# A change to a kernel

A Trainium2 kernel in raw Bass. Each change is traced through the code before it is run; then its result is given, and at the end why.

## The inputs

From the reference program:

~~~python
D_MODEL = 1024
BATCH = 1
SEQ = 256
DEPTH = 2
DEC_BATCH = 8
DEC_SEQ = 8
PAST_LEN = 2048
PAGE_SIZE = 128
N_EVEN = (DEPTH + 1) // 2
N_ODD = DEPTH // 2
NORM_EPS = 1e-6
MLA_HEADS = 8
MLA_NOPE = 64
MLA_ROPE = 32
MLA_V = 64
MLA_Q_RANK = 384
MLA_KV_RANK = 256
MLA_LAT = MLA_KV_RANK + MLA_ROPE
MLA_SCALE = (MLA_NOPE + MLA_ROPE) ** -0.5
ROPE_THETA = 10000.0
Q_BLOCK = 128
RWKV_HEADS = 8
RWKV_HEAD = 64
RWKV_DIM = RWKV_HEADS * RWKV_HEAD
RWKV_W_LORA = 64
RWKV_A_LORA = 64
RWKV_G_LORA = 128
RWKV_PROJ = 3 * RWKV_DIM + RWKV_W_LORA + RWKV_A_LORA + RWKV_G_LORA
RWKV_SPLITS = [RWKV_DIM, 2 * RWKV_DIM, 3 * RWKV_DIM, 3 * RWKV_DIM + RWKV_W_LORA, 3 * RWKV_DIM + RWKV_W_LORA + RWKV_A_LORA]
RWKV_LN_EPS = 64e-5
EVEN_IN = MLA_Q_RANK + MLA_LAT + RWKV_PROJ
EVEN_MIX = MLA_HEADS * MLA_V + RWKV_DIM
GLA_HEADS = 4
GLA_DK = 128
GLA_DV = 256
GLA_KDIM = GLA_HEADS * GLA_DK
GLA_VDIM = GLA_HEADS * GLA_DV
GLA_GATE_RANK = 16
GLA_GATE_NORM = 16.0
GLA_CHUNK = 64
D_FF = 2816
~~~

The reference program's inputs, by name, type and shape:

~~~text
x_prompt: float32 [1, 256, 1024]
x_sample: float32 [8, 8, 1024]
cache_mla: float32 [1, 160, 128, 288]
state_rwkv: float32 [1, 8, 8, 64, 64]
state_rwkv_shift: float32 [1, 8, 1792]
state_gla: float32 [1, 8, 4, 128, 256]
page_table: int32 [8, 16]
norm_mix_even: float32 [1, 1024]
norm_ffn_even: float32 [1, 1024]
w_in_even: float32 [1, 1024, 2464]
mla_q_norm: float32 [1, 384]
mla_kv_norm: float32 [1, 256]
mla_w_uq: float32 [1, 384, 768]
mla_w_uk: float32 [1, 256, 8, 64]
mla_w_uv: float32 [1, 256, 8, 64]
rwkv_mu: float32 [1, 1792]
rwkv_w0: float32 [1, 512]
rwkv_w2: float32 [1, 64, 512]
rwkv_a0: float32 [1, 512]
rwkv_a2: float32 [1, 64, 512]
rwkv_g2: float32 [1, 128, 512]
rwkv_k_k: float32 [1, 8, 64]
rwkv_k_a: float32 [1, 8, 64]
rwkv_r_k: float32 [1, 8, 64]
rwkv_ln_g: float32 [1, 8, 64]
rwkv_ln_b: float32 [1, 8, 64]
w_out_even: float32 [1, 1024, 1024]
ffn_w_gu_even: float32 [1, 1024, 5632]
ffn_w_down_even: float32 [1, 2816, 1024]
norm_mix_odd: float32 [1, 1024]
norm_ffn_odd: float32 [1, 1024]
w_in_odd: float32 [1, 1024, 3088]
gla_a2: float32 [1, 16, 512]
gla_ab: float32 [1, 512]
gla_norm: float32 [1, 4, 256]
w_out_odd: float32 [1, 1024, 1024]
moe_router: float32 [1, 1024, 8]
moe_w_gu: float32 [1, 8, 1024, 7168]
moe_w_down: float32 [1, 8, 3584, 1024]
final_norm: float32 [1024]
~~~

## The kernel

This version passes the check below. Parts that the changes do not touch are left out, as marked.

~~~python
from contextlib import ExitStack
import numpy as np
import concourse.bass as bass
from concourse import mybir
F32 = mybir.dt.float32
F32R = mybir.dt.float32r
I32 = mybir.dt.int32
ALU = mybir.AluOpType
ACT = mybir.ActivationFunctionType
AX_X = mybir.AxisListType.X
P = 128
D = 1024
DC = D // P
SEQ, NB, DS = 256, 8, 8
TOK = SEQ + NB * DS
TILES = [(0, P), (P, P), (2 * P, NB * DS)]
PAST, PAGE = 2048, 128
NPAGE = PAST // PAGE
H = 8
NOPE, ROPE, VD = 64, 32, 64
QR, KVR = 384, 256
LAT = KVR + ROPE
# ... lines 23 to 32 left out
DFF, DFE = 2816, 3584
# ... lines 34 to 105 left out
    cols, at, parts = {}, 0, []
# ... lines 107 to 114 left out
        self.sem, self.n = sem, 0
def done(eng, ins, sig):
    ins.then_inc(sig.sem, 1)
    sig.n += 1
    eng.wait_ge(sig.sem, sig.n)
    return sig.n
def model(nc, A, O):
# ... lines 122 to 124 left out
    def sem(name):
        names[0] += 1
        layer_sems.append(nc.alloc_semaphore(f"{name}_{names[0]}"))
        return layer_sems[-1]
# ... lines 129 to 137 left out
    def sbuf(scope, name, shape, dt=F32):
        names[0] += 1
        return scope.enter_context(nc.sbuf_tensor(f"{name}_{names[0]}", shape, dt))
    with ctx:
        CC, _ = constants()
        consts = sbuf(ctx, "consts", [P, sum(n for _, n in CC.values())])
        def C(name, rows=P, lo=0, hi=None):
# ... lines 145 to 182 left out
        at, r_ = 0, []
# ... lines 184 to 206 left out
        def store(eng, dst, src):
            eng.dma_start(dst, src).then_inc(stored.sem, 16)
            stored.n += 16
        def load(eng, dst, src, sig):
            eng.dma_start(dst, src).then_inc(sig.sem, 16)
# ... lines 212 to 239 left out
        def rms_steps(name, src, chunks, gain, dst, width, eps=EPS, bank=7, scratch=None):
# ... lines 241 to 265 left out
        def projection(name, w_dram, pieces, outs, src, norm=None):
            NS, NSP, NBK = 4, 3, 8
            with ExitStack() as st:
# ... lines 269 to 273 left out
                landed = [sem(f"{name}_landed{i}") for i in range(NS)]
# ... lines 275 to 280 left out
                def shape(n):
                    _, _, width, tile, _, _ = outs[n]
                    return ps[n % NBK][0:width, 0:TOK] if tile is None else ps[n % NBK][0:TILES[tile][1], 0:width]
                def take(eng, which, pieces_from, pieces_to):
                    for n, (piece, _, _, _, who, fn) in enumerate(outs):
                        if who == which and pieces_from <= piece < pieces_to:
                            eng.wait_ge(full, n + 1)
                            fn(eng, shape(n)).then_inc(taken[who], 1)
                with nc.Block() as block:
                    @block.sync
                    def _(sp):
                        w = w_dram.rearrange("(c p) n -> p c n", p=P)
                        for i, (at, n) in enumerate(pieces):
                            if i >= NS:
                                sp.wait_ge(split, i - NS + 1)
                            sp.dma_start(view(ring, i % NS, i), w[:, :, at:at + n]).then_inc(landed[i % NS], 16)
                    @block.scalar
                    def _(s):
                        if norm:
                            norm[2](s)
                        for i in range(len(pieces)):
                            if i >= NSP:
                                s.wait_ge(full, sum(o[0] <= i - NSP for o in outs))
                            s.wait_ge(landed[i % NS], 16 * (i // NS + 1))
# ... lines 305 to 341 left out
        with ExitStack() as ev:
# ... lines 343 to 348 left out
            with ExitStack() as ml:
# ... lines 350 to 353 left out
                table = sbuf(ml, "page_table", [1, NB * NPAGE], I32)
# ... lines 355 to 359 left out
                with ExitStack() as st:
                    NS, NSP, NBK = 4, 3, 6
# ... lines 362 to 374 left out
                    landed = [sem(f"proj_landed{i}") for i in range(NS)]
# ... lines 376 to 387 left out
                    with nc.Block() as block:
                        @block.sync
                        def _(sp):
                            w = A["w_in_even"][0].rearrange("(c p) n -> p c n", p=P)
                            def load_piece(i):
# ... lines 393 to 395 left out
                                sp.dma_start(piece_view(ring, i % NS, i), w[:, :, at:at + n]).then_inc(landed[i % NS], 16)
                            sp.dma_start(consts[:, 0:257], A["consts"][:, 0:257]).then_inc(ident_in, 16)
                            for t in range(2):
                                sp.dma_start(xtok[t], A["x_prompt"][0, t * P:(t + 1) * P, :]).then_inc(x_in[t], 16)
                            sp.dma_start(xtok[2][0:64, :], A["x_sample"].rearrange("b t d -> (b t) d")).then_inc(x_in[2], 16)
# ... lines 401 to 416 left out
                        def _(t):
                            t.wait_ge(ident_in, 16)
                            for g in range(6):
                                i, half = g // 2, g % 2
# ... lines 421 to 457 left out
                        def _(s):
# ... lines 459 to 463 left out
                            for g in range(0, 6, 2):
                                s.wait_ge(turned, g + 1)
                                i, half = g // 2, g % 2
# ... lines 467 to 471 left out
                            def split_hi(i):
                                if i >= NSP:
                                    s.wait_ge(full, sum(o[0] <= i - NSP for o in outs))
                                s.wait_ge(landed[i % NS], 16 * (i // NS + 1))
# ... lines 476 to 484 left out
                            for i in range(1, len(pieces)):
# ... lines 486 to 489 left out
                                if i == ROOT2_AT:
                                    s.wait_ge(sum2_full, 1)
                                    s.activation(rsq, ps[6][:, 0:TOK], ACT.Sqrt, bias=C("eps"), scale=1.0 / QR)
                                    s.activation(rskv, ps[7][:, 0:TOK], ACT.Sqrt, bias=C("eps"), scale=1.0 / KVR).then_inc(rt2_ready, 1)
                        @block.vector
                        def _(v):
                            for g in range(1, 6, 2):
                                v.wait_ge(turned, g + 1)
                                i, half = g // 2, g % 2
                                r = TILES[i][1]
                                v.tensor_copy(xT[:, 4 * half:4 * half + 4, TILES[i][0]:TILES[i][0] + r],
# ... lines 501 to 512 left out
                            def take(piece):
                                for n, (p_, _, width, dst) in enumerate(outs):
                                    if p_ == piece:
                                        v.wait_ge(full, n + 1)
                                        ins = v.tensor_tensor(dst, ps[n % NBK][0:width, 0:TOK], rstd[0:width, :], ALU.mult)
# ... lines 518 to 528 left out
                            for i in range(2, len(pieces)):
# ... lines 530 to 535 left out
                                for at, rs, dst, chunks, g in ((RSQ_AT, rsq, qcT, 3, "mla_q_norm"), (RSKV_AT, rskv, latT, 2, "mla_kv_norm")):
                                    if i == at:
                                        v.wait_ge(rt2_ready, 1)
                                        dv(v, v.reciprocal(rs, rs))
                                        for k in range(chunks):
                                            v.scalar_tensor_tensor(out=dst[:, k, :], in0=dst[:, k, :], scalar=V(g, k), in1=rs, op0=ALU.mult, op1=ALU.mult)
                            take(len(pieces) - 2)
                            take(len(pieces) - 1)
# ... lines 544 to 549 stand in the diff
                pgR = flat_hT[:, 2 * CB * NQ:2 * CB * NQ + 2 * NPAGE * ROPE].rearrange("p (b n r) -> p b n r", b=2, n=NPAGE)
                olS = mixT[:, 4:8, :].rearrange("p c t -> p (c t)")[:, 0:2 * H * 64].rearrange("p (c h q) -> p c h q", c=2, h=H)
                qsl = [qcT[:, :, :].rearrange("p c t -> p (c t)")[:, 0:512].rearrange("p (b q) -> p b q", b=NB), qhigh[:, :, :]]
                q_dram = nc.dram_tensor("q_rows_dram", [CB, 32, NB * NQ], F32).ap()
                q_in, q_in_pool = [sem(f"q_in_{x}") for x in ("first", "second")], [sem(f"q_in_pool_{x}") for x in ("even", "odd")]
# ... lines 555 to 587 stand in the diff
                         l_full, l_act, l_dve, lk_full, lk_ready, qp_ready) = (sem(x) for x in (
                             "ukt_full", "ukt_ready", "nope_full", "nope_ready", "rope_full", "rope_act", "rope_dve", "krope_full",
                             "krope_ready", "rot_full", "rot_free", "rot_cos", "qlat_full", "qlat_act", "qlat_dve", "latk_full", "latk_ready", "qp_ready"))
# ... lines 591 to 594 left out
                        top = sbuf(st, "prompt_max", [P, H, 2])
                        ntop = sbuf(st, "prompt_bias", [P, H, 2])
                        tot = sbuf(st, "prompt_sum", [P, H, 2])
                        inv = sbuf(st, "prompt_inv", [P, H, 2])
                        q_rope = sbuf(st, "q_rope", [ROPE, NB, NQ])
                        shifted = sbuf(st, "shifted", [P, TOK])
                        (p_score, p_top, p_exp, p_prob, p_turn, p_col, p_val, p_ol, p_uv, p_mix, q_turned, q_low, q_stored, table_ready, last_taken) = (
                            sem(x) for x in ("p_score", "p_top", "p_exp", "p_prob", "p_turn", "p_col", "p_val", "p_ol", "p_uv", "p_mix",
                                             "q_turned", "q_compact", "q_stored", "table_ready", "last_cols_taken"))
                        STEPS = H + 4
                        with nc.Block() as block:
                            @block.sync
# ... lines 607 to 613 stand in the diff
                                sp.wait_ge(q_low, 2)
                                for c in range(2):
                                    sp.dma_start(q_dram[4 * c:4 * c + 4].rearrange("c r q -> (c r) q"), qsl[c].rearrange("p b q -> p (b q)")).then_inc(q_stored, 16)
                                sp.wait_ge(q_turned, 2)
                                sp.dma_start(q_dram[CB - 1], q_rope[:, :, :].rearrange("p b q -> p (b q)")).then_inc(q_stored, 16)
# ... lines 619 to 624 stand in the diff
                                g.wait_ge(r_dve, 1)
                                po(g, g.tensor_tensor(qpT[:, :, :], qpe, C("cos").rearrange("p (o t) -> p o t", o=1).to_broadcast([P, 2, TOK]), ALU.mult))
                                g.wait_ge(rot_free, 2)
                                po(g, g.tensor_tensor(qpT[:, :, :], qpT[:, :, :], qsw, ALU.add))
                                g.sem_inc(qp_ready, 1)
                                g.wait_ge(l_act, H)
                                g.wait_ge(l_dve, H)
                                for c in range(2):
                                    g.tensor_copy(qsl[c].rearrange("p b (h t) -> p b h t", h=H),
                                                  qlT[:, c, :, SEQ:TOK].rearrange("p h (b t) -> p b h t", b=NB)).then_inc(q_low, 1)
# ... lines 635 to 644 left out
                            def _(t):
# ... lines 646 to 650 left out
                                for pr in range(4):
                                    for c in range(2):
                                        mm = t.transpose(ps[4 + pr // 2][:, (pr % 2) * KVR + c * P:(pr % 2) * KVR + (c + 1) * P],
# ... lines 654 to 662 left out
                                for i in range(2 * H):
# ... lines 664 to 668 left out
                                    t.matmul(ps[i % 4][:, 0:TOK], ukT[(h % 2) * 64:(h % 2) * 64 + 64, h // 2, c * P:(c + 1) * P],
                                             qnT[(h % 2) * 64:(h % 2) * 64 + 64, h // 2, :], start=True, stop=True).then_inc(l_full, 1)
# ... lines 671 to 676 left out
                                    if i == 11:
                                        t.wait_ge(kro_ready, 1)
                                        t.wait_ge(rot_free, 2)
                                        for i_, (lo, r) in enumerate(TILES):
                                            for c_ in range(2):
                                                t.transpose(ps[4 + i_][0:r, c_ * P:(c_ + 1) * P], latT[:, c_, lo:lo + r], C("ident"))
                                            t.transpose(ps[4 + i_][0:r, KVR:LAT], kroT[0:ROPE, lo:lo + r], C("ident", ROPE, 0, ROPE)).then_inc(lk_full, 1)
                                def scores(h):
                                    if h >= 3:
                                        t.wait_ge(p_exp, h - 2)
                                    for q0, k1, at in ((0, P, 0), (P, SEQ, P)):
                                        for c in range(3):
                                            rows = slice(ROPE * (h % 4), ROPE * (h % 4) + ROPE)
                                            if c < 2:
                                                t.matmul(ps[h % 3][:, at:at + k1], qlT[:, c, h, q0:q0 + P], latT[:, c, 0:k1], start=(c == 0), stop=False)
# ... lines 692 to 694 left out
                                    mm.then_inc(p_score, 1)
# ... lines 696 to 723 left out
                                t.wait_ge(l_act, H)
                                t.wait_ge(l_dve, H)
# ... lines 726 to 742 left out
                            def _(s):
                                for i in range(4):
                                    s.wait_ge(n_full, i + 1)
                                    s.activation(qnT[:, i, :], ps[i][:, 0:TOK], ACT.Copy).then_inc(n_ready, 1)
                                s.wait_ge(r_full, 1)
                                s.activation(qpe[:, 0, :], ps[6][:, 0:TOK], ACT.Copy).then_inc(r_act, 1)
                                for i in range(0, 2 * H, 2):
                                    s.wait_ge(l_full, i + 1)
                                    s.activation(qlT[:, 0, i // 2, :], ps[i % 4][:, 0:TOK], ACT.Copy).then_inc(l_act, 1)
                                for i, (lo, r) in enumerate(TILES):
                                    s.wait_ge(lk_full, i + 1)
                                    s.activation(latK[0:r, i, :], ps[4 + i][0:r, 0:LAT], ACT.Copy).then_inc(lk_ready, 1)
                                for h in range(STEPS + 1):
                                    if h < H:
# ... lines 757 to 763 left out
                                    if 0 <= h - 2 < H:
# ... lines 765 to 774 left out
                            def _(v):
                                v.wait_ge(table_in.sem, 16)
                                v.tensor_scalar(table[:, :], table[:, :], 0, A["cache_mla"].shape[1] - 1, ALU.max, ALU.min).then_inc(table_ready, 1)
# ... lines 778 to 781 left out
                                for g in range(2):
                                    last = v.tensor_copy(ukT[:, 2 * g:2 * g + 2, :], ps[4 + g][:, :].rearrange("p (a c) -> p a c", a=2))
# ... lines 784 to 790 left out
                                for i in range(1, 2 * H, 2):
                                    v.wait_ge(l_full, i + 1)
                                    v.tensor_copy(qlT[:, 1, i // 2, :], ps[i % 4][:, 0:TOK]).then_inc(l_dve, 1)
# ... lines 794 to 798 left out
                                v.tensor_copy(q_rope[:, :, :].rearrange("p b (h t) -> p b h t", h=H),
                                              ps[7][0:ROPE, :].rearrange("p (h b t) -> p b h t", h=H, b=NB)).then_inc(q_turned, 1)
                                for h in range(STEPS + 1):
                                    if 0 <= h - 4 < H:
# ... lines 803 to 807 left out
                                    if h < H:
                                        v.wait_ge(p_score, h + 1)
# ... lines 810 to 815 left out
                                    if 0 <= h - 1 < H:
                                        o = h - 1
                                        v.wait_ge(p_exp, o + 1)
                                        dv(v, v.reciprocal(inv[:, o, :], tot[:, o, :]))
# ... lines 820 to 830 stand in the diff
                    prnew = mw[0:NQ, 3 * HALF * P + 2 * NQ:3 * HALF * P + 4 * NQ].rearrange("p (b q) -> p b q", b=2)
                    orow = mixT[:, 4:8, :].rearrange("p c t -> p (c t)")[:, 2 * H * 64:2 * H * 64 + KVR]
                    small = sbuf(st, "srows", [P, 8 + 2 + 8 * NB])
# ... lines 834 to 837 left out
                    (s_full, mx_ready, ex_ready, pt_full, pt_taken, new_full, new_taken, other_full, gap_ready, part_ready, total_ready, both_full, weight_ready,
                     v_half, v_full, o_ready, ot_full, ol_ready, zeroed, pg_turned, ov_full) = (
                        sem(x) for x in ("sscore_full", "smax_ready", "sexp_ready", "probs_turned", "probs_taken", "newprobs_turned", "newprobs_taken",
                                         "other_max_full", "max_gap_ready", "part_ready", "part_total_ready", "both_totals_full", "weight_ready",
                                         "values_half", "values_full", "orow_ready", "orow_turned", "olat_ready", "newkeys_zeroed", "pages_turned", "ov_full"))
# ... lines 843 to 866 stand in the diff
                                t.wait_ge(q_in[b] if b < 2 else q_in_pool[b % 2], 64 * max(b // 2, 1))
                                if b >= 2:
                                    t.wait_ge(pg_turned, NT * (b - 1))
                                t.wait_ge(ex_ready, b)
                                for c in range(CB):
                                    for half in range(2):
                                        few = slice(HALF * half, HALF * half + HALF)
                                        for k in range(4):
                                            rows = slice(32 * k, 32 * k + 32)
                                            keys = pgT[rows, b % 2, few, 32 * c:32 * c + 32] if c < CB - 1 else pgR[rows, b % 2, few, :]
                                            t.matmul(ps[k][64 * half:64 * half + 64, 0:256].rearrange("p (i r) -> p i r", i=HALF), qrep[rows, b % 2, c, :], keys,
                                                     start=(c == 0), stop=(c == CB - 1), tile_position=(32 * k, 64 * half))
                                new = slice(SEQ + b * DS, SEQ + (b + 1) * DS)
# ... lines 880 to 883 left out
                            def turn_probs(b):
                                t.wait_ge(ex_ready, b + 1)
                                t.wait_ge(pt_taken, 2 * b)
                                for i in range(HALF):
# ... lines 888 to 896 left out
                            def turn_new(b):
                                t.wait_ge(gap_ready, b + 1)
                                t.transpose(SMALL[0:NQ, 192:192 + NQ], pad[:, b % 2, :], C("ident", NQ, 0, NQ)).then_inc(new_full, 1)
# ... lines 900 to 903 left out
                            def values(b, quads):
                                t.wait_ge(pt_taken, 2 * b + quads + 1)
                                if quads == 0:
                                    t.wait_ge(o_ready, b)
# ... lines 908 to 914 stand in the diff
                                t.wait_ge(new_taken, b + 1)
                                t.matmul(VAL[0:64, 0:KVR], prnew[:, b % 2, :], latK[0:NQ, 2, 0:KVR], start=False, stop=True).then_inc(v_full, 1)
# ... lines 917 to 952 left out
                        def _(v):
                            def maximum(b):
# ... lines 955 to 957 left out
                                dv(v, v.tensor_reduce(mx2[0:NQ, 1:2], snew, AX_X, ALU.max))
                                dv(v, v.tensor_reduce(mrow[:, b:b + 1], mx2, AX_X, ALU.max))
# ... lines 960 to 966 stand in the diff
                            for b in range(NB):
                                turns(b + 2, (0, 1))
                                if b + 1 < NB:
                                    maximum(b + 1)
                                v.wait_ge(other_full, b + 1)
                                v.scalar_tensor_tensor(out=gap[:, b:b + 1], in0=SMALL[:, 128:129], scalar=mrow[:, b:b + 1], in1=mrow[:, b:b + 1],
                                                       op0=ALU.max, op1=ALU.subtract).then_inc(gap_ready, 1)
                                turns(b + 2, (2,))
                                v.wait_ge(part_ready, b + 1)
                                v.scalar_tensor_tensor(out=total[:, b:b + 1], in0=esum[:, b, 0:1], scalar=esum[:, b, 1:2], in1=part[:, b:b + 1],
                                                       op0=ALU.add, op1=ALU.mult).then_inc(total_ready, 1)
                                turns(b + 2, (3, 4))
                                v.wait_ge(both_full, b + 1)
                                dv(v, v.reciprocal(weight[:, b:b + 1], SMALL[:, 129:130]))
                                v.tensor_tensor(weight[:, b:b + 1], weight[:, b:b + 1], part[:, b:b + 1], ALU.mult).then_inc(weight_ready, 1)
                            v.wait_ge(ov_full, 1)
                            dv(v, v.tensor_copy(mixT[:, 0:4, SEQ:TOK], ps[4][:, 0:256].rearrange("p (g t) -> p g t", g=4)))
                        @block.scalar
                        def _(s):
                            def exponentials(b):
                                s.wait_ge(mx_ready, b + 1)
                                s.wait_ge(pt_full, 2 * b)
                                s.wait_ge(zeroed, b + 1)
                                s.activation(Prow.rearrange("p (i k r) -> p k i r", i=HALF, k=4), BIG.rearrange("p k (i r) -> p k i r", i=HALF), ACT.Exp,
                                             bias=bias[:, b:b + 1], scale=SCALE, accum_out=esum[:, b, 0:1])
                                s.activation(pad[:, b % 2, b * DS:(b + 1) * DS], snew, ACT.Exp, bias=bias[0:NQ, b:b + 1], scale=SCALE,
                                             accum_out=esum[0:NQ, b, 1:2]).then_inc(ex_ready, 1)
                            def out_row(b):
                                s.wait_ge(weight_ready, b + 1)
                                s.wait_ge(v_full, b + 1)
                                s.activation(orow, VAL[:, 0:KVR], ACT.Copy, scale=weight[:, b:b + 1]).then_inc(o_ready, 1)
                            def out_cols(b):
                                s.wait_ge(ot_full, b + 1)
                                s.activation(olS[:, :, :, b * DS:(b + 1) * DS], SMALL[:, 0:2 * NQ].rearrange("p (c h q) -> p c h q", c=2, h=H), ACT.Copy)\
                                 .then_inc(ol_ready, 1)
                            exponentials(0)
                            for b in range(NB):
# ... lines 1004 to 1012 left out
                                s.wait_ge(new_full, b + 1)
# ... lines 1014 to 1021 left out
            with ExitStack() as rk:
# ... lines 1023 to 1032 left out
                with ExitStack() as st:
# ... lines 1034 to 1047 left out
                    (sh_full, lr_full, lr_ready, mixed, st_full, st_free, tg_ready, lo_full, lo_act, sq_ready,
                     kk_full, kk_var, kk_root, rn_ready, rx_ready, bc_full, kk_ready, ex_in, ex_out, bo_ready, bo_full, b_ready, k_ready, bks_ready, bonus_ready,
                     v_full, v_taken, row_full, row_act, ar_ready) = (sem(x) for x in (
# ... lines 1051 to 1069 left out
                    with nc.Block() as block:
# ... lines 1071 to 1187 left out
                        def _(s):
# ... lines 1189 to 1191 left out
                            for n in range(8):
                                s.wait_ge(lo_full, n + 1)
                                c = n % 4
                                dst, bias = (t3, "rwkv_w0") if n < 4 else (t5, "rwkv_a0")
                                s.activation(dst[:, c, :], ps[c][:, 0:TOK], ACT.Sigmoid, bias=V(bias, c)).then_inc(lo_act, 1)
# ... lines 1197 to 1199 left out
                            for i in range(3):
                                s.wait_ge(v_full, i + 1)
# ... lines 1202 to 1223 left out
                        def _(t):
# ... lines 1225 to 1249 left out
                            for i, (lo, r) in enumerate(TILES):
# ... lines 1251 to 1255 left out
                                mm.then_inc(v_full, 1)
# ... lines 1257 to 1333 left out
                with ExitStack() as st:
# ... lines 1335 to 1358 left out
                    def four(bank, at):
# ... lines 1360 to 1482 left out
                    def _(v):
# ... lines 1484 to 1489 left out
                        def advance(c):
# ... lines 1491 to 1493 left out
                            v.tensor_tensor(ST[:, c + 1, :, :], Q[:, c, :, :], four(7, 0), ALU.add).then_inc(s_sum, 1)
                            v.wait_ge(s_sum, c)
                            v.tensor_tensor(ST[:, c + 1, :, :], ST[:, c + 1, :, :], decayed(c), ALU.mult).then_inc(s_ready, 1)
                        def y_add(c):
                            v.wait_ge(y_full, 1 if c == 1 else NCH - 1)
                            v.tensor_tensor(yv[:, :, chunk(c)], yv[:, :, chunk(c)], four(2 + c // 2, 256 * (c % 2)), ALU.add).then_inc(y_added, 1)
# ... lines 1500 to 1526 left out
                        v.tensor_tensor(ST[:, 1, :, :], four(Q_BANK[0], 0), decayed(0), ALU.mult).then_inc(s_ready, 1)
                        v.tensor_copy(yv[:, :, chunk(0)], four(Q_BANK[0], 256)).then_inc(q_dve, 1)
# ... lines 1529 to 1538 left out
                        v.tensor_copy(yv[:, :, chunk(2)], four(Q_BANK[2], 256)).then_inc(q_dve, 1)
# ... lines 1540 to 1542 left out
                        v.tensor_tensor(yv[:, :, SEQ:TOK], SY[:, :, 1, :], four(5, 0), ALU.add).then_inc(y2_ready, 1)
# ... lines 1544 to 1551 left out
                    def _(s):
# ... lines 1553 to 1562 left out
                        for c in (1, 3):
                            s.wait_ge(q_full, c // 2 + 1)
                            s.activation(Q[:, c, :, :], four(Q_BANK[c], 0), ACT.Copy)
                            s.activation(yv[:, :, chunk(c)], four(Q_BANK[c], 256), ACT.Copy).then_inc(q_act, 1)
# ... lines 1567 to 1574 left out
        with ExitStack() as od:
            FC, GU, KG, HALF = DFF // P, DFF // 256, DC // 2, 2048
# ... lines 1577 to 1606 left out
            with ExitStack() as st:
                NS, NSP = 4, 3
# ... lines 1609 to 1631 left out
                landed = [sem(f"landed{n}") for n in range(NS)]
# ... lines 1633 to 1641 left out
                def consumed(i):
                    if i < GU0:
                        return full, 2 * (i + 1)
                    if i < ODD0:
                        half = 0 if i < DN0 else dn[i - DN0][0]
# ... lines 1647 to 1659 left out
                with seam:
                    @block.sync
                    def _(sp):
# ... lines 1663 to 1668 left out
                        for i in range(PIECES):
# ... lines 1670 to 1679 left out
                            dst = ring[:, i % NS, 0:size(i)]
                            if i < GU0:
                                sp.dma_start(dst.rearrange("p (c n) -> p c n", c=DC), w_out[:, :, 256 * i:256 * (i + 1)]).then_inc(landed[i % NS], 16)
                            elif i < DN0:
                                g, half = divmod(i - GU0, 2)
                                for a in range(2):
                                    sp.dma_start(dst.rearrange("p (c a n) -> p c a n", c=KG, a=2)[:, :, a, :],
                                                 w_gu[:, KG * half:KG * (half + 1), a, g * 256:(g + 1) * 256]).then_inc(landed[i % NS], 16)
                            elif i < ODD0:
                                half, k, n = dn[i - DN0]
                                sp.dma_start(dst.rearrange("p (c n) -> p c n", c=n), w_dn[:, k:k + n, 512 * half:512 * (half + 1)]).then_inc(landed[i % NS], 16)
                            else:
                                at, n = odd[i - ODD0]
                                sp.dma_start(dst.rearrange("p (c n) -> p c n", c=DC), w_odd[:, :, at:at + n]).then_inc(landed[i % NS], 16)
                            if i == ODD0 + 3:
                                sp.wait_ge(dn_full, 8)
                                sp.dma_start(ga2, A["gla_a2"][0]).then_inc(ga_in, 16)
# ... lines 1697 to 1700 left out
                    def _(t):
# ... lines 1702 to 1739 left out
                        for i in range(GU0, DN0):
                            g, half = divmod(i - GU0, 2)
# ... lines 1742 to 1759 left out
                        for i in range(DN0, ODD0):
                            half, k0, n = dn[i - DN0]
# ... lines 1762 to 1775 left out
                        for n, (piece, at, width, tile, _) in enumerate(outs):
# ... lines 1777 to 1793 left out
                            if 0 <= wave < 4:
                                pair, quad = divmod(wave, 2)
# ... lines 1796 to 1833 left out
                    def _(s):
                        def split_hi(i):
                            if i >= NSP:
                                s.wait_ge(*consumed(i - NSP))
                            s.wait_ge(landed[i % NS], 16 * sum(landings[i % NS:i + 1:NS]))
# ... lines 1839 to 1910 left out
                    def _(v):
# ... lines 1912 to 1930 left out
                        def chain(wave):
                            pair, quad = divmod(wave, 2)
# ... lines 1933 to 2109 left out
            with ExitStack() as st:
                NS, NSP = 4, 3
# ... lines 2112 to 2125 left out
                landed = [sem(f"out_landed{n}") for n in range(NS)]
# ... lines 2127 to 2149 left out
                with nc.Block() as block:
                    @block.sync
                    def _(sp):
                        w_out = A["w_out_odd"][0].rearrange("(c p) n -> p c n", p=P)
                        for i in range(DC):
                            if i >= NS:
                                sp.wait_ge(split, i - NS + 1)
                            sp.dma_start(ring2[:, i % NS, :].rearrange("p (c n) -> p c n", c=DC), w_out[:, :, P * i:P * (i + 1)]).then_inc(landed[i % NS], 16)
                            if i == NS - 1:
                                sp.dma_start(wr, A["moe_router"][0].rearrange("(c p) e -> p c e", p=P)).then_inc(wr_in, 16)
# ... lines 2160 to 2176 left out
                        sp.dma_start(gain_row[:, :], A["final_norm"].rearrange("(o d) -> o d", o=1).to_broadcast([P, D])).then_inc(gain_in, 16)
                        def y_store(job):
                            for y in range(4):
# ... lines 2180 to 2182 left out
                                else:
                                    sp.dma_start(y_jobs[bass.ds(job, 1), :, :, 256 * y:256 * (y + 1)].rearrange("j r s d -> (j r) s d"), src).then_inc(y_out, 16)
# ... lines 2185 to 2204 left out
                        for i, (lo, r) in enumerate(TILES):
                            sp.wait_ge(f_out, i + 1)
                            dst = (O["y_prompt"][0, lo:lo + r, :] if i < 2 else O["y_sample"].rearrange("b t d -> (b t) d"))
# ... lines 2208 to 2210 left out
                    def _(g):
                        for lo in range((STATIC - 1) * CAP, (STATIC + 7) * CAP, SEQ):
                            n = min(SEQ, (STATIC + 7) * CAP - lo)
                            g.dma_start(y_dram[lo:lo + n, :], A["x_prompt"][0, 0:n, :]).then_inc(finite, 16)
                        for i in range(3):
                            g.wait_ge(rows_out[i], 16)
                        def fetch_job(j, base):
# ... lines 2218 to 2222 left out
                            for s_ in range(SG):
                                g.indirect_dma_start(x_rows[:, s_, :], None, x_quarters[:, :], bass.IndirectOffsetOnAxis(x_index[:, s_:s_ + 1], 0)).then_inc(x_landed[s_], 16)
# ... lines 2225 to 2228 left out
                        def first_rows():
                            for i, (lo, r) in enumerate(TILES):
                                g.indirect_dma_start(y_first[i][0:r, :], None, y_dram[:, :], bass.IndirectOffsetOnAxis(y_index[0:r, i, 0:1], 0)).then_inc(first_in, 16)
# ... lines 2232 to 2243 left out
                        for i, (lo, r) in enumerate(TILES):
                            g.indirect_dma_start(y_last[0:r, i, :], None, y_dram[:, :], bass.IndirectOffsetOnAxis(y_index[0:r, i, 1:2], 0)).then_inc(last_in[i], 16)
                    @block.tensor
                    def _(t):
# ... lines 2248 to 2332 left out
                        def rows(n):
# ... lines 2334 to 2437 left out
                    def _(s):
                        def split_hi(i):
                            if i >= NSP:
                                s.wait_ge(full, i - NSP + 1)
                            s.wait_ge(landed[i % NS], 16 * (i // NS + 1))
# ... lines 2443 to 2528 left out
                    def _(v):
# ... lines 2530 to 2669 left out
                        def row_numbers():
                            here, at, two = (hrow[:, lo:lo + 3 * n].rearrange("p (i j) -> p i j", i=3) for lo, n in ((768, MAXJOB), (832, MAXJOB), (896, 2)))
                            for rows, tiles in ((P, slice(0, 2)), (64, slice(2, 3))):
# ... lines 2673 to 2681 left out
                                v.tensor_scalar(y_index[0:rows, tiles, :], two_, 0.0, None, ALU.add).then_inc(index_ready, 1)
# ... lines 2683 to 2764 left out
def kernel(**inputs):
# ... lines 2766 to 2768 left out
    arrays, A, O = {}, {}, {}
    for name, a in list(inputs.items()) + [("consts", constants()[1])]:
        a = np.ascontiguousarray(a)
        arrays[f"in_{name}"] = a
        A[name] = nc.dram_tensor(f"in_{name}", a.shape, mybir.dt.from_np(a.dtype), kind="ExternalInput").ap()
    for name, shape in _OUTS:
        O[name] = nc.dram_tensor(f"out_{name}", shape, F32, kind="ExternalOutput").ap()
# ... lines 2776 to 2778 left out
~~~

## The check

Each version is built for the chip and then run in the instruction-level simulator with its race detector on. The run must end, and the outputs must be finite and agree with the reference within bounds. A version can fail by a data race, a semaphore race, a deadlock, NaN or inf, wrong values, a read of memory that it has not written, or a refusal by the build. The simulator fills memory that was never written with NaN and refuses most reads of bytes that still belong to an earlier tile.

## Change 1, to the kernel above

~~~diff
--- before.py
+++ after.py
@@ -544,6 +544,7 @@
                 pages01 = sbuf(ml, "pages01", [P, 2, NPAGE, LAT])
                 pgT = sbuf(ml, "pgT", [P, 2, NPAGE, KVR])
                 page_in = [[sem(f"page_in{b}_{q}") for q in range(4)] for b in range(4)]
+                page_in_pool = [sem(f"page_in_pool{b}") for b in range(4)]
                 flat_hT = hT[:, :, :].rearrange("p c t -> p (c t)")
                 NQ, CB = H * DS, LAT // 32
                 qrep = flat_hT[:, 0:2 * CB * NQ].rearrange("p (b c q) -> p b c q", b=2, c=CB)
@@ -555,33 +556,42 @@
                 def load_queries(eng, b, landed):
                     for g in range(4):
                         eng.dma_start(qrep[32 * g:32 * g + 32, b % 2, :, :], q_dram[:, :, NQ * b:NQ * (b + 1)].rearrange("c r q -> r c q")).then_inc(landed, 16)
-                def page_rows(b, quads):
+                def page_rows(b, quads, engine=mybir.EngineType.SP):
                     rows = {}
                     for quad in quads:
                         at = b * NPAGE + 4 * quad
                         _, rows[quad] = nc.values_load_multi_w_load_instructions(
-                            table[0:1, at:at + 4], engines=(mybir.EngineType.SP,), min_val=0, max_val=A["cache_mla"].shape[1] - 1,
+                            table[0:1, at:at + 4], engines=(engine,), min_val=0, max_val=A["cache_mla"].shape[1] - 1,
                             skip_runtime_bounds_check_because="VectorE has clamped the table to the pool")
                     return rows
-                def load_pages(sp, b, dst, rows):
+                HALF = NPAGE // 2
+                def load_pages(eng, b, rows, landed=None):
                     for quad in rows:
                         for n in range(4):
-                            sp.dma_start(dst[:, 4 * quad + n, :], A["cache_mla"][0, bass.ds(rows[quad][n], 1)].rearrange("o p c -> (o p) c"))\
-                              .then_inc(page_in[b % 4][quad], 16)
-                QUADS, NT = (0, 2, 1, 3), 5
-                def turn(v, b, pages, e):
-                    quad = QUADS[min(e, 3)]
-                    v.wait_ge(page_in[b % 4][quad], 64 * (b // 4 + 1))
-                    if e < 4:
-                        four = slice(4 * quad, 4 * quad + 4)
-                        return v.transpose(pgT[:, b % 2, four, :], pages[:, four, 0:KVR])
-                    return v.transpose(pgR[:, b % 2, :, :], pages[:, :, KVR:LAT])
+                            eng.dma_start(pages[b % 4][quad // 2][:, 4 * (quad % 2) + n, :], A["cache_mla"][0, bass.ds(rows[quad][n], 1)].rearrange("o p c -> (o p) c"))\
+                               .then_inc(landed or page_in[b % 4][quad], 16)
+                QUADS, NT = (0, 2, 1, 3), 6
+                TURNS = ((0, False), (2, False), (1, False), (1, True), (3, False), (3, True))
+                def turn(v, b, e):
+                    quad, rope = TURNS[e]
+                    if quad == 3 and b >= 4:
+                        v.wait_ge(page_in_pool[b % 4], 64)
+                    else:
+                        v.wait_ge(page_in[b % 4][quad], 64 * (b // 4 + 1))
+                    half = pages[b % 4][quad // 2]
+                    if rope:
+                        return v.transpose(pgR[:, b % 2, HALF * (quad // 2):HALF * (quad // 2) + HALF, :], half[:, :, KVR:LAT])
+                    return v.transpose(pgT[:, b % 2, 4 * quad:4 * quad + 4, :], half[:, 4 * (quad % 2):4 * (quad % 2) + 4, 0:KVR])
                 with ExitStack() as qs:
-                    qlT = sbuf(qs, "qlT", [P, 2, H, TOK])
-                    qpT = sbuf(qs, "qpT", [P, 2, TOK])
+                    qlT = sbuf(ml, "qlT", [P, 2, H, TOK])
+                    pages3 = sbuf(ml, "pages3_low", [P, HALF, LAT])
+                    pages = [[pages01[:, b, 0:HALF, :], pages01[:, b, HALF:NPAGE, :]] for b in range(2)]
+                    pages += [[qlT[:, c, :, 0:LAT] for c in range(2)], [pages3[:, :, :], None]]
                     with ExitStack() as st:
-                        qnT = sbuf(st, "qnT", [P, 4, TOK])
-                        ukT = sbuf(st, "ukT", [P, 4, KVR])
+                        qpT = sbuf(st, "qpT", [P, 2, TOK])
+                        flat3 = pages3[:, :, :].rearrange("p n c -> p (n c)")
+                        qnT = flat3[:, 0:4 * TOK].rearrange("p (c t) -> p c t", c=4)
+                        ukT = flat3[:, 4 * TOK:4 * TOK + 4 * KVR].rearrange("p (a k) -> p a k", a=4)
                         ksw = sbuf(st, "ksw", [P, TOK])
                         qpe, qsw = hT[:, 0:2, :], mixT[:, 0:2, :]
                         (ukt_full, ukt_ready, n_full, n_ready, r_full, r_act, r_dve, k_full, kro_ready, rot_full, rot_free, cos_ready,
@@ -607,7 +617,7 @@
                             def _(sp):
                                 sp.wait_ge(table_ready, 1)
                                 for b in range(2):
-                                    load_pages(sp, b, pages01[:, b], page_rows(b, QUADS))
+                                    load_pages(sp, b, page_rows(b, QUADS))
                                 sp.wait_ge(lk_ready, 3)
                                 store(sp, O["new_mla_prompt"][0, 0].rearrange("(t p) c -> p t c", p=P), latK[:, 0:2, :])
                                 store(sp, O["new_mla_sample"][0].rearrange("b t c -> (b t) c"), latK[0:64, 2, :])
@@ -619,6 +629,14 @@
                                 sp.wait_ge(q_stored, 48)
                                 for b in range(2):
                                     load_queries(sp, b, q_in[b])
+                                sp.wait_ge(l_full, 2 * H)
+                                load_pages(sp, 3, page_rows(3, (0, 1)))
+                                low = page_rows(2, (0, 2))
+                                sp.wait_ge(p_score, H // 2)
+                                load_pages(sp, 2, low)
+                                high = page_rows(2, (1, 3))
+                                sp.wait_ge(p_score, H)
+                                load_pages(sp, 2, high)
                             @block.gpsimd
                             def _(g):
                                 g.wait_ge(r_act, 1)
@@ -820,11 +838,10 @@
                                         v.tensor_scalar(prow[:, o % NPR, 0:P], prow[:, o % NPR, 0:P], inv[:, o, 0:1], None, ALU.mult)
                                         v.tensor_scalar(prow[:, o % NPR, P:384], prow[:, o % NPR, P:384], inv[:, o, 1:2], None, ALU.mult).then_inc(p_prob, 1)
                                     if h < 2 * NT:
-                                        turn(v, h // NT, pages01[:, h // NT], h % NT)
+                                        turn(v, h // NT, h % NT)
                 with ExitStack() as st:
-                    pages23 = sbuf(st, "pages23", [P, 2, NPAGE, LAT])
-                    pages = [pages01[:, 0], pages01[:, 1], pages23[:, 0], pages23[:, 1]]
-                    HALF = NPAGE // 2
+                    pages3_high = sbuf(st, "pages3_high", [P, HALF, LAT])
+                    pages[3][1] = pages3_high[:, :, :]
                     Prow = mw[:, 0:HALF * P]
                     pad = mw[0:NQ, HALF * P:HALF * P + 2 * NQ].rearrange("p (b k) -> p b k", b=2)
                     pr = mw[:, HALF * P + 2 * NQ:3 * HALF * P + 2 * NQ].rearrange("p (b i q) -> p b i q", b=2, i=HALF)
@@ -843,24 +860,29 @@
                     with nc.Block() as block:
                         @block.sync
                         def _(sp):
-                            for b in range(2, NB):
-                                rows = page_rows(b, QUADS)
-                                if b >= 4:
-                                    sp.wait_ge(v_half, b - 3)
-                                load_pages(sp, b, pages[b % 4], {q: rows[q] for q in QUADS[0:2]})
-                                if b >= 4:
-                                    sp.wait_ge(v_full, b - 3)
-                                load_pages(sp, b, pages[b % 4], {q: rows[q] for q in QUADS[2:4]})
+                            load_pages(sp, 3, page_rows(3, (2, 3)))
+                            for b in range(4, NB):
+                                rows = page_rows(b, (0, 2, 1))
+                                sp.wait_ge(v_half, b - 3)
+                                load_pages(sp, b, {q: rows[q] for q in (0, 2)})
+                                sp.wait_ge(v_full, b - 3)
+                                load_pages(sp, b, {1: rows[1]})
                             sp.wait_ge(stored.sem, stored.n)
                         @block.gpsimd
                         def _(g):
+                            g.memset(pad[:, 0, :], 0.0).then_inc(zeroed, 1)
                             for b in range(NB):
-                                if b >= 2:
-                                    g.wait_ge(new_full, b - 1)
-                                g.memset(pad[:, b % 2, :], 0.0).then_inc(zeroed, 1)
+                                if b + 1 < NB:
+                                    if b:
+                                        g.wait_ge(new_full, b)
+                                    g.memset(pad[:, (b + 1) % 2, :], 0.0).then_inc(zeroed, 1)
                                 if b + 2 < NB:
                                     g.wait_ge(s_full, b + 1)
                                     load_queries(g, b + 2, q_in_pool[b % 2])
+                                if 4 <= b + 3 < NB:
+                                    rows = page_rows(b + 3, (3,), mybir.EngineType.Pool)
+                                    g.wait_ge(v_full, b)
+                                    load_pages(g, b + 3, rows, page_in_pool[(b + 3) % 4])
                         @block.tensor
                         def _(t):
                             def scores(b):
@@ -908,7 +930,7 @@
                                 for i in range(4 * quads, 4 * quads + 4):
                                     for half in range(2):
                                         mm = t.matmul(VAL[64 * half:64 * half + 64, 0:KVR], pr[:, b % 2, i, NQ * half:NQ * half + NQ],
-                                                      pages[b % 4][:, HALF * half + i, 0:KVR], start=(i == 0), stop=(half == 1 and i == HALF - 1))
+                                                      pages[b % 4][half][:, i, 0:KVR], start=(i == 0), stop=(half == 1 and i == HALF - 1))
                                 if quads == 0:
                                     mm.then_inc(v_half, 1)
                             def new_values(b):
@@ -960,7 +982,7 @@
                                 v.tensor_scalar(bias[:, b:b + 1], mrow[:, b:b + 1], -SCALE, None, ALU.mult).then_inc(mx_ready, 1)
                             def turns(b, es):
                                 for e in es if b < NB else ():
-                                    turn(v, b, pages[b % 4], e).then_inc(pg_turned, 1)
+                                    turn(v, b, e).then_inc(pg_turned, 1)
                             v.memset(mx2[:, 1:2], -3.0e38)
                             dv(v, v.memset(esum[:, :, :], 0.0))
                             maximum(0)
~~~

### Trace

1. The diff in order.
 - Hunk 1: four semaphores `page_in_pool`.
 - Hunk 2: `page_rows` takes an engine; `load_pages` writes `pages[b % 4][quad // 2]`; NT goes from 5 to 6 with a `TURNS` table; `turn` writes pgT or half of pgR; qlT moves to `ml`; `pages3_low` is added; qnT and ukT become views of it; qpT moves to the inner stack.
 - Hunk 3: SP's loads for requests 0 and 1 use the new signature.
 - Hunk 4: SP loads pages of requests 3 and 2 during the prompt phase.
 - Hunk 5: the prompt-phase `turn` call; `pages23` is replaced by `pages3_high`.
 - Hunk 6: SP and gpsimd load loops, memset order, quad 3 on the Pool queue.
 - Hunk 7: the index of the values matmul. Hunk 8: the signature inside `turns`.

2. Aliases in pages3_low. It holds 8*288 = 2304 floats per partition; qnT takes 4*320 = 1280 and ukT 4*256 = 1024, exactly 2304. Could SP's request 3 load land while the views are still read? SP does `sp.wait_ge(l_full, 2 * H)` = 16, and each of the 16 matmuls reading ukT and qnT carries `then_inc(l_full, 1)`. The increments sit on the matmuls, which complete in program order by the Trainium skill's TensorE page, so 16 covers all the printed reads. The load writes quads 0 and 1, both in half 0, which is pages3_low. Closed.

3. Pages of request 2 in qlT. Half c is `qlT[:, c, :, 0:LAT]`, columns 0 to 287 of eight heads. Quads 0 and 2 cover heads 0 to 3, at c = 0 and c = 1, and wait for p_score 4; quads 1 and 3 cover heads 4 to 7 and wait for 8. `scores(h)` reads only head h and increments once on its last matmul. Columns 256 to 287 are also read by gpsimd's two copies to `qsl`; is that ordered? SP has already passed `sp.wait_ge(q_low, 2)` on its own queue, and both copies increment q_low. qlT's earlier writers are ordered through l_act and l_dve, on which the tensor engine waits. Closed.

4. Prompt-phase turns. STEPS + 1 = 13 trips and 2 * NT = 12, so h = 0..11 gives six turns each for requests 0 and 1. The rope turn e = 3 reads all of half 0 after e = 0 waited for quad 0 and itself waits for quad 1; e = 5 reads half 1 after quads 2 and 3. pgR receives both halves for requests 0 and 1. Closed.

5. Hunk 6 on gpsimd. Pool's quad 3 loads: b = 1 loads request 4 after v_full 1, b = 4 loads request 7 after v_full 4. Each `page_in_pool` gets 4*16 = 64 once, and `turn` waits 64 for b >= 4. The zeroed counts are 1 up front, then 2 at b = 0 and 3 at b = 1 after new_full 1; exponentials(b) needs b + 1. The v_full wait in trip b concerns values of request b - 1, which needs from Pool only work issued earlier, a memset among it. SP's quads 0, 2, 1 make page_in reach 128 for requests 4 to 7. Closed.

6. Space. Before, the prompt phase held qlT, qpT, qnT and ukT; now pages3_low replaces the last two at equal size. The sample phase holds 20480 + 9216 + 9216 = 38912 bytes against 36864, growth of 2 KiB; the full sum cannot be formed from the printed lines.

7. Sample-phase turns against NT = 6. The vector loop, printed without gaps and outside every hunk, calls `turns(b + 2, (0, 1))`, `turns(b + 2, (2,))` and `turns(b + 2, (3, 4))`. Does anything call e = 5? No: five turns per request, each with `then_inc(pg_turned, 1)`. The tensor engine waits `t.wait_ge(pg_turned, NT * (b - 1))`, now 6 per request. So `(3, True)`, the rope half of pages 8 to 15, is never turned for requests 2 to 7, and the count runs short.

8. Running the counts. Vector trip 0 turns request 2: pg_turned 5.
 - Trip 1: `turns(3, (0, 1))` makes 7, then `maximum(2)`. scores(2) needs 6: met, although pgR's half 1 in slot 0 still holds request 0's rope keys.
 - Trip 1 ends at 10. Trip 2: two turns of request 4 make 12; scores(3) needs 12: just met, then `maximum(3)` passes. Trip 2 ends at 15.
 - Trip 3: `turns(5, (0, 1))` makes 17. scores(4) needs 6*3 = 18 and stays blocked. The vector engine goes next to `maximum(4)`, which reduces the new-key scores `snew` and the scores of request 4. Its wait stands in left-out lines 955 to 957, but a maximum of request 4's scores must follow scores(4). The eighteenth increment is `turns(5, (2,))`, after `maximum(4)` in vector program order. Each engine waits on the other.

9. Could the stale rope reads of step 8 be reported first as a race? The stale half of pgR was written in the prompt block and is never rewritten, so it is no unordered access. turns(4) writes pgT slot 0 after `maximum(2)` in trip 1, which follows scores(2), so that reuse is ordered too. Stale rope scores are finite and would surface only in a final comparison that the run does not reach.

10. Weighing. The new aliases and the Pool loads close by their waits. The missing sixth turn gives wrong scores from request 2 onward, but the wait for 18 against 17 is reached on every schedule before any output is compared. The forecast is a hang in the sample phase at request 4.

Verdict before the run: it deadlocks (chance of passing: 3 in 100).

### Result

The version deadlocked.

~~~text
DeadlockException: Deadlock detected!
simulate(): machine quiescent with 20 timeline(s) still parked — deadlock:
  core 0 I-18869: parked on SemWait { wait: SyncWait { sync_type: semaphore, id: 204, ant_name: Some("values_half_159"), wait_mode: sem_ge_imm, wait_value: Some(3), wait_reg: None }, receive_overhead_ns: 0 }
  core 0 I-18901: parked on SemWait { wait: SyncWait { sync_type: semaphore, id: 205, ant_name: Some("values_full_160"), wait_mode: sem_ge_imm, wait_value: Some(3), wait_reg: None }, receive_overhead_ns: 8 }
  core 0 I-2930: parked on SemWait { wait: SyncWait { sync_type: semaphore, id: 210, ant_name: Some("pages_turned_165"), wait_mode: sem_ge_imm, wait_value: Some(18), wait_reg: None }, receive_overhead_ns: 12 }
  core 0 I-3603: parked on SemWait { wait: SyncWait { sync_type: semaphore, id: 191, ant_name: Some("sscore_full_146"), wait_mode: sem_ge_imm, wait_value: Some(5), wait_reg: None }, receive_overhead_ns: 7 }
[cut]
~~~

## Trying a fix

Steps 7 and 8 found it: `pages_turned` 18 is the tensor engine before scores(4), and `sscore_full` 5 is likely maximum(4). `values_half` 3 is SP's load of request 6; `values_full` 3 is Pool's quad 3. The loop must call turn 5.

~~~diff
--- before.py
+++ after.py
@@ -998,5 +998,5 @@
                                 v.scalar_tensor_tensor(out=total[:, b:b + 1], in0=esum[:, b, 0:1], scalar=esum[:, b, 1:2], in1=part[:, b:b + 1],
                                                        op0=ALU.add, op1=ALU.mult).then_inc(total_ready, 1)
-                                turns(b + 2, (3, 4))
+                                turns(b + 2, (3, 4, 5))
                                 v.wait_ge(both_full, b + 1)
                                 dv(v, v.reciprocal(weight[:, b:b + 1], SMALL[:, 129:130]))
~~~

Each request from 2 on now gives six increments, so scores(b) finds 6 * (b - 1), and both halves of pgR are fresh. The added turn waits only for quad 3, as turn 4 already does, and follows maximum(b), so its slot is free. Pool's load depends on earlier requests only. What remains is a race or wrong value in the new aliases that the hang hid, or one resting on left-out lines; that risk is modest. Chance of passing: 87 in 100.

The patched version passed the check.

The pass confirms that with the sixth turn the waits are met and the outputs agree, with no race reported; it was not run on a chip. The patch cures the fault: entry 5 is really transposed, and no wait is loosened. It gives up no part of the change. What the counts need is that all six entries are called in each trip; no run tried entry 5 in another of the three `turns` calls. The call of `maximum(4)` is printed as `maximum(b + 1)`, but the wait inside it stands in left-out lines, as the "likely" says. No run tested the other hunks alone.

## Why change 1 failed

A wait for `NT * (b - 1)` increments shows that requests 2 to b are fully turned only if each of them gets `NT` calls that raise `pg_turned`. Before the change `NT` was 5 and the vector loop's calls named entries 0 to 4, so the two agreed. By the code, a chip would be harmed too: the eighteenth increment stands behind `maximum(4)`, which needs the scores that wait for it. The six requests give only 30 increments in all, no other printed line raises `pg_turned`, and scores(7) needs 36 (not run on a chip).

The trace in hindsight. The forecast was right. Step 7 found the uncalled sixth turn and step 8 decided the case; its counts recount correctly. Step 8 inferred the wait inside `maximum` from left-out lines; the parked `sscore_full` wait supports it. The stale rope keys of steps 7 and 8, for requests 2 to 7, never reached a comparison in the failing run; the patched version lacks them, since it calls entry 5. Its pass, with the aliases, Pool loads and 2 KiB growth kept, agrees with what steps 2, 3 and 5 found and settles the open sum of step 6, for the simulator and build.

To carry over. When a change alters how many pieces a helper's table holds and a wait multiplies by that count, list every caller that names pieces by index, including those outside the diff, and recount the increments per trip against the wait.
